# Splitting the combined expert-row gather into separate u-row and v-row rings, with their own gathers, semaphores and waits

A Trainium2 kernel in raw Bass, reviewed for correctness before it was run.

## The reference

~~~python
import math
import jax, jax.numpy as jnp
from jax import lax
import numpy as np
D_MODEL = 1024
BATCH = 1
SEQ = 1024
DEPTH = 1
D_MIX = D_MODEL
SB_HEADS = 8
HEAD_DIM = 64
SB_WIDTH = SB_HEADS * HEAD_DIM
CONV_GROUPS = 8
CONV_WIDTH = D_MIX - SB_WIDTH
CONV_K = 3
SB_BLOCK = 128
N_KEYS = 128
N_EXPERTS = N_KEYS * N_KEYS
PEER_HEADS = 8
PEER_DK = 256
D_HALF = PEER_DK // 2
PEER_TOPK = 16
PEER_CHUNK = 128
EPS = 1e-6
kernel_name = "hymba_sb_conv_peer_block"
def rmsnorm(x, g):
    xf = x.astype(jnp.float32)
    y = xf * lax.rsqrt(jnp.mean(xf * xf, axis=-1, keepdims=True) + EPS)
    return (y * g.astype(jnp.float32)).astype(x.dtype)
def stick_breaking_attention(q, k, v):
    S = q.shape[2]
    scale = 1.0 / math.sqrt(q.shape[-1])
    outs = []
    for i in range(S // SB_BLOCK):
        t0 = i * SB_BLOCK
        L = t0 + SB_BLOCK
        qb = q[:, :, t0:L].astype(jnp.float32)
        kb = k[:, :, :L].astype(jnp.float32)
        vb = v[:, :, :L].astype(jnp.float32)
        z = jnp.einsum('bhqd,bhkd->bhqk', qb, kb) * scale
        t_pos = t0 + jnp.arange(SB_BLOCK)[:, None]
        s_pos = jnp.arange(L)[None, :]
        mask = s_pos < t_pos
        log_1m = jnp.where(mask, jax.nn.log_sigmoid(-z), 0.0)
        suffix = lax.cumsum(log_1m, axis=3, reverse=True) - log_1m
        a = jnp.where(mask, jnp.exp(jax.nn.log_sigmoid(z) + suffix), 0.0)
        outs.append(jnp.einsum('bhqk,bhkd->bhqd', a, vb))
    return jnp.concatenate(outs, axis=2).astype(q.dtype)
def short_gated_conv(gb, gc, hc, conv_w, conv_b):
    S = hc.shape[1]
    u = gc * hc
    up = jnp.pad(u, ((0, 0), (CONV_K - 1, 0), (0, 0)))
    y = sum(conv_w[j] * up[:, j:j + S] for j in range(CONV_K)) + conv_b
    return gb * y
def peer(xn, wq, keys, u_tab, v_tab):
    B, S, D = xn.shape
    xt = xn.reshape(-1, PEER_CHUNK, D)
    def chunk(xc):
        q = (xc @ wq).reshape(PEER_CHUNK, PEER_HEADS, PEER_DK).astype(jnp.float32)
        s1 = jnp.einsum('thd,hnd->thn', q[..., :D_HALF], keys[0].astype(jnp.float32))
        s2 = jnp.einsum('thd,hnd->thn', q[..., D_HALF:], keys[1].astype(jnp.float32))
        v1, i1 = lax.top_k(s1, PEER_TOPK)
        v2, i2 = lax.top_k(s2, PEER_TOPK)
        cand = (v1[..., :, None] + v2[..., None, :]).reshape(PEER_CHUNK, PEER_HEADS, PEER_TOPK * PEER_TOPK)
        cand_idx = (i1[..., :, None] * N_KEYS + i2[..., None, :]).reshape(PEER_CHUNK, PEER_HEADS, PEER_TOPK * PEER_TOPK)
        best, pos = lax.top_k(cand, PEER_TOPK)
        idx = jnp.take_along_axis(cand_idx, pos, axis=-1)
        g = jax.nn.softmax(best, axis=-1)
        u = u_tab[idx]
        act = jax.nn.gelu(jnp.einsum('td,thkd->thk', xc, u))
        w = g.astype(xc.dtype) * act
        return jnp.einsum('thk,thkd->td', w, v_tab[idx])
    return lax.map(chunk, xt).reshape(B, S, D)
def setup_inputs(seed: int = 0) -> dict:
    key = jax.random.key(seed)
    ks = jax.random.split(key, 14)
    f32 = jnp.float32
    nrm = lambda k, shape, s: jax.random.normal(k, shape, f32) * s
    gain = lambda k, shape: 1.0 + 0.02 * jax.random.normal(k, shape, f32)
    return {
        "x": jax.random.normal(ks[0], (BATCH, SEQ, D_MODEL), f32),
        "mix_norm_g": gain(ks[1], (DEPTH, D_MODEL)),
        "w_in": nrm(ks[2], (DEPTH, D_MODEL, 3 * SB_WIDTH + 3 * CONV_WIDTH), D_MODEL ** -0.5),
        "conv_w": nrm(ks[3], (DEPTH, CONV_K, CONV_WIDTH), 0.5),
        "conv_b": nrm(ks[4], (DEPTH, CONV_WIDTH), 0.02),
        "attn_out_g": gain(ks[5], (DEPTH, SB_WIDTH)),
        "conv_out_g": gain(ks[6], (DEPTH, CONV_WIDTH)),
        "w_out": nrm(ks[7], (DEPTH, D_MIX, D_MODEL), D_MIX ** -0.5),
        "ffn_norm_g": gain(ks[8], (DEPTH, D_MODEL)),
        "peer_wq": nrm(ks[9], (DEPTH, D_MODEL, PEER_HEADS * PEER_DK), D_MODEL ** -0.5),
        "peer_keys": nrm(ks[10], (DEPTH, 2, PEER_HEADS, N_KEYS, D_HALF), D_HALF ** -0.5),
        "peer_u": nrm(ks[11], (DEPTH, N_EXPERTS, D_MODEL), D_MODEL ** -0.5),
        "peer_v": nrm(ks[12], (DEPTH, N_EXPERTS, D_MODEL), 0.5),
        "final_norm_g": gain(ks[13], (D_MODEL,)),
    }
def reference(x, mix_norm_g, w_in, conv_w, conv_b, attn_out_g, conv_out_g, w_out,
              ffn_norm_g, peer_wq, peer_keys, peer_u, peer_v, final_norm_g):
    B, S, D = x.shape
    for layer in range(DEPTH):
        h = rmsnorm(x, mix_norm_g[layer])
        proj = h @ w_in[layer]
        q, k, v, gb, gc, hc = jnp.split(proj, 6, axis=-1)
        heads = lambda t: t.reshape(B, S, SB_HEADS, HEAD_DIM).transpose(0, 2, 1, 3)
        o_attn = stick_breaking_attention(heads(q), heads(k), heads(v))
        o_attn = o_attn.transpose(0, 2, 1, 3).reshape(B, S, SB_WIDTH)
        o_conv = short_gated_conv(gb, gc, hc, conv_w[layer], conv_b[layer])
        mixed = jnp.concatenate([rmsnorm(o_attn, attn_out_g[layer]),
                                 rmsnorm(o_conv, conv_out_g[layer])], axis=-1)
        x = x + mixed @ w_out[layer]
        xn = rmsnorm(x, ffn_norm_g[layer])
        x = x + peer(xn, peer_wq[layer], peer_keys[layer], peer_u[layer], peer_v[layer])
    return rmsnorm(x, final_norm_g)
_drawn_inputs = setup_inputs
def setup_inputs(seed=0):
    import zlib
    import numpy as np
    out = dict(_drawn_inputs(seed))
    spreads = {}
    factors = {}
    for name, (base, spread) in spreads.items():
        noise = np.random.default_rng([zlib.crc32(name.encode()), seed]).standard_normal(out[name].shape)
        drawn = base * np.exp(spread * noise) if base else spread * noise
        out[name] = __import__('jax').numpy.asarray(drawn.astype(out[name].dtype))
    for name, factor in factors.items():
        out[name] = (out[name] * factor).astype(out[name].dtype)
    return out
~~~

## The kernel before

This version passed the check below.

Parts that the change does not touch are left out, as marked.

~~~python
from contextlib import ExitStack
import concourse.bass as bass
from concourse import mybir
F32 = mybir.dt.float32
BF16 = mybir.dt.bfloat16
U32 = mybir.dt.uint32
ALU = mybir.AluOpType
ACT = mybir.ActivationFunctionType
AX_X = mybir.AxisListType.X
P = 128
EPS = 1e-6
GELU_CUBE = 0.044715
GELU_SCALE = 1.5957691216057308
LOWEST = -3.0e38
MASKED = -1.0e30
D = 1024
KD = D // P
S = 1024
CHUNKS = S // P
BATCHES = [[0], [1, 2], [3, 4, 5], [6, 7]]
TMAX = max(len(b) for b in BATCHES) * P
HEADS, DH = 8, 64
W = HEADS * DH
JW = W // P
PH, TOPK, NKEYS = 8, 16, 128
LISTS = 2 * PH
SLOTS = PH * TOPK
GROUP = 4
GROUPS = SLOTS // GROUP
EARLY_PARTS = 1
PARTS = 3
RING = 2 * GROUP
PE_COLS = 512
BANKS = 6
WSLOTS = 8
KEYS_STAY = 2
KEEP = 4
# ... lines 38 to 129 left out
COST = {"gate_h": 0.9, "conv_taps": 1.6, "att_soft": 0.8, "att_carry": 0.6, "gain_mix": 1.2, "add_mix": 1.3,
# ... lines 131 to 134 left out
LONG_STEP = 2.0
BY_TOKENS = ("proj", "query", "key_scores", "top_keys", "gate_h", "conv_taps")
# ... lines 137 to 239 left out
    if name == "gate_h":
        return [("proj", args[0], proj_tiles().index(("gc", args[1])))]
    if name == "conv_taps":
        return [("proj", args[0], proj_tiles().index(("gb", args[1])))]
    if name == "att_exp":
        return [("att", args[0])]
    if name == "root_mix":
        return [("sum", args[0])]
    if name == "add_mix":
        return [("out", *args, part) for part in range(2)]
    if name == "store_query":
        return [("query", *args)]
    if name == "top_keys":
        return [("key_scores", *args)]
    return []
def build(nc, x, w_in, w_out, wq, keys, uv, cols_in, g_ffn, g_fin, out):
    line = timeline()
    wide_from = wide_groups(line)
    phases = [("pe", "turn_keys"), ("act", "store_keys")] + [ph[1:] for ph in line if ph[0] == "front"]
    use_no, bank_no, before, freed_by, free_count = {}, {}, {}, {}, {"act": 0, "dve": 0}
    turns, holder = {"all": 0, "att": 0, "mix": 0}, {}
    for eng, name, *args in phases:
        for u in bank_uses(name, args):
            use_no[u] = len(use_no)
            pool_of = "att" if u[0] == "att" else "mix" if u[0] in ("sum", "out", "turn_xn") else "all"
            choice = {"all": range(BANKS), "att": range(2, BANKS), "mix": range(2)}[pool_of]
            bank_no[u] = choice[turns[pool_of] % len(choice)]
            turns[pool_of] += 1
            before[u] = holder.get(bank_no[u])
            holder[bank_no[u]] = u
        for u in bank_frees(name, args):
            free_count[eng] += 1
            freed_by[u] = (eng, free_count[eng])
    per_batch = len(proj_tiles()) + KD + LISTS
    n_tiles = per_batch * len(BATCHES)
    loads = [(name, *args) for _, name, *args in phases if name in ("load_x", "load_x_again")]
    x_loads = {what: i + 1 for i, what in enumerate(loads)}
    searches = [(args[0], args[1]) for _, name, *args in phases if name == "experts"]
    search_no = {what: i + 1 for i, what in enumerate(searches)}
    def found(c, h):
        hs = heads_per_search(batch_of(c))
        return search_no[(c, h // hs * hs)]
    wt_proj = lambda bi, i: bi * per_batch + i
    wt_out = lambda bi, k: bi * per_batch + len(proj_tiles()) + k
    wt_query = lambda bi, t: bi * per_batch + len(proj_tiles()) + KD + t
    att_list = [m for b in BATCHES for c in b for m in att_blocks(c)]
    att_no = {m: i for i, m in enumerate(att_list)}
    carry_no = {m: i + 1 for i, m in enumerate(m for m in att_list if m[2] > 0)}
    with ExitStack() as ctx:
        def sb(name, shape, dt=F32):
            return ctx.enter_context(nc.sbuf_tensor(name, shape, dt))
        def sem(name):
            return ctx.enter_context(nc.semaphore(name))
        ring = sb("ring", [P, RING, 2 * D])
        wpool = sb("wpool", [P, WSLOTS, KD * P])
        kT = sb("kT", [P, JW, S])
        vN = sb("vN", [P, CHUNKS, W])
        hT = sb("hT", [P, KD, TMAX])
        qT = sb("qT", [P, JW, TMAX])
        ocT = sb("ocT", [P, JW, TMAX])
        xb = sb("xb", [P, 2, D])
        xn = sb("xn", [P, 2, D])
        acc = sb("acc", [P, 2, D])
        lt = sb("lt", [P, 2, 512])
        lb = sb("lb", [P, 2, 512])
        rs = sb("rs", [P, 512])
        ab = sb("ab", [P, 2, 512])
        srch = sb("srch", [P, 10 * 4 * TOPK])
        idx = sb("idx", [P, KEEP, SLOTS], U32)
        gate = sb("gate", [P, KEEP, SLOTS])
        cur_idx = sb("cur_idx", [P, RING], U32)
        diag = sb("diag", [P, 2, GROUP, P])
        ident = sb("ident", [P, P])
        neg_tri = sb("neg_tri", [P, P])
# ... lines 314 to 319 left out
        ffn_gain = sb("ffn_gain", [P, D])
        cols = sb("cols", [P, 8 * JW])
        gm = cols[:, 0:KD]
        ga = cols[:, KD:KD + 2 * JW].rearrange("p (a j) -> p a j", a=2)
        cw = cols[:, 4 * JW:7 * JW].rearrange("p (a j) -> p a j", a=3)
        cb = cols[:, 7 * JW:8 * JW]
        tail = sb("tail", [P, JW, 2])
        st = sb("st", [P, 16])
        dots = sb("dots", [P, RING])
        g_sq = sb("g_sq", [P, RING])
        g_xg = sb("g_xg", [P, RING])
        g_cu = sb("g_cu", [P, RING])
        g_ex = sb("g_ex", [P, RING])
        g_de = sb("g_de", [P, RING])
        g_re = sb("g_re", [P, RING])
        g_w = sb("g_w", [P, RING])
        gs = sb("gs", [P, 3, PH])
        hflat = hT[:, :, :].rearrange("p k t -> p (k t)")
        oflat = ocT[:, :, :].rearrange("p k t -> p (k t)")
        xbflat = xb[:, :, :].rearrange("p a d -> p (a d)")
        key_src = ring[:, 0, :].rearrange("p (t n) -> p t n", t=LISTS)
        keys_home = vN[:, CHUNKS // 2:, :].rearrange("p c n -> p (c n)")
        key_dst = keys_home.rearrange("p (t n) -> p t n", t=LISTS)
        hcs = lb[:, 0, :]
        cu = rs[:, 0:TMAX + 2]
        ct = ab[:, 0, :]
        qt_tile = lambda t: qT[:, t % 2, :]
        def tk(c, half, what, h=None):
            lc = BATCHES[batch_of(c)].index(c)
            o = lc * 4 * SLOTS + (2 * half + what) * SLOTS
            v = oflat[:, o:o + SLOTS]
            if h is not None:
                v = v[:, h * TOPK:(h + 1) * TOPK]
            return v
        NPAIR = TOPK * TOPK
        left_pairs = lb[:, :, :].rearrange("p a t -> p (a t)")
# ... lines 356 to 362 left out
        def big(c):
            if c == 0:
                return xn[:, 1, :], acc[:, 1, :]
            return hflat[:, 0:4 * NPAIR], hflat[:, 4 * NPAIR:8 * NPAIR]
        vacc = ctx.enter_context(nc.psum_tensor("vacc", [P, PE_COLS], F32))
        banks = [ctx.enter_context(nc.psum_tensor(f"bank{i}", [P, 512], F32)) for i in range(BANKS)]
        o_ps = ctx.enter_context(nc.psum_tensor("o_ps", [P, 512], F32))
        bank = lambda u: banks[bank_no[u]]
        x2_d = nc.dram_tensor("x2_scratch", (CHUNKS, P, D), F32).ap()
        xn_d = nc.dram_tensor("xn_scratch", (CHUNKS, P, D), F32).ap()
        keys_d = nc.dram_tensor("keys_scratch", (P, LISTS * NKEYS), F32).ap()
# ... lines 374 to 395 left out
        s_sfx = sem("s_sfx")
        s_o = sem("s_o")
        s_sq = sem("s_sq")
        s_gain = sem("s_gain")
        s_r2 = sem("s_r2")
        s_fgain = sem("s_fgain")
        s_xn2 = sem("s_xn2")
        s_spx = sem("s_spx")
        s_tk = sem("s_tk")
        s_gd = sem("s_gd")
        s_ge = sem("s_ge")
        s_exp = sem("s_exp")
        s_chunk = [sem(f"s_chunk{i}") for i in range(2)]
        s_idx = sem("s_idx")
        s_go = sem("s_go")
        s_gat = [sem(f"s_gat{i}") for i in range(RING)]
        s_dot = sem("s_dot")
        s_gsq = sem("s_gsq")
        s_gxg = sem("s_gxg")
        s_gcu = sem("s_gcu")
        s_gex = sem("s_gex")
        s_gde = sem("s_gde")
        s_gre = sem("s_gre")
        s_gw = sem("s_gw")
        s_vd = sem("s_vd")
        s_diag = sem("s_diag")
        s_vp = sem("s_vp")
        s_fsum = sem("s_fsum")
        s_fsq = sem("s_fsq")
        s_fg = sem("s_fg")
        s_y = sem("s_y")
        s_out = sem("s_out")
        block = ctx.enter_context(nc.Block())
        N_SMALL = 8
        BODIES = GROUPS // 2
# ... lines 431 to 436 left out
        def gather_line(eng_group, eng_front, me):
            for kind, *rest in line:
                if kind == "front":
                    if rest[0] == me:
                        eng_front(rest[1], rest[2:])
                elif eng_group is None:
                    continue
                elif kind == "group":
# ... lines 445 to 455 left out
        def _(sp):
            sp.dma_start(cols[:, :], cols_in).then_inc(s_const, 16)
            for half in range(2):
                sp.dma_start(key_src.rearrange("p (h a) d -> p h a d", a=2)[:, :, half, :],
                             keys[0, half].rearrange("h n d -> n h d")).then_inc(s_keyload, 16)
            state = {"x": 0, "w": 0}
            def last_use(n):
# ... lines 463 to 468 left out
            def load_w():
# ... lines 470 to 474 left out
                if i < len(proj_tiles()):
                    kind, j = proj_tiles()[i]
                    col = {"q": 0, "k": 1, "v": 2, "gb": 3, "gc": 4, "hc": 5}[kind] * W + j * P
                    src = w_in[0, :, col:col + P].rearrange("(k p) n -> p k n", p=P)
                    dst = wpool[:, n % WSLOTS, :].rearrange("p (k n) -> p k n", k=KD)
                elif i < len(proj_tiles()) + KD:
                    k = i - len(proj_tiles())
                    src = w_out[0, k * P:(k + 1) * P, :]
                    dst = wpool[:, n % WSLOTS, :]
                else:
                    t = i - len(proj_tiles()) - KD
                    src = wq[0, :, t * P:(t + 1) * P].rearrange("(k p) n -> p k n", p=P)
                    dst = wpool[:, n % WSLOTS, :].rearrange("p (k n) -> p k n", k=KD)
                sp.dma_start(dst, src).then_inc(s_w[n % WSLOTS], 16)
            def front(name, args):
                if name == "load_x":
# ... lines 491 to 494 left out
                    if first_of_batch and c > 0:
                        sp.wait_ge(s_full, use_no[("key_scores", batch_of(c) - 1, LISTS - 1)] + 1)
                    sp.dma_start(xb[:, 0, :], x[0, c * P:(c + 1) * P, :]).then_inc(s_x, 16)
                elif name == "load_x_again":
# ... lines 499 to 516 left out
                elif name == "load_chunk":
# ... lines 518 to 524 left out
                    sp.dma_start(xn[:, c % 2, :], xn_d[c]).then_inc(s_chunk[c % 2], 16)
                    sp.dma_start(acc[:, c % 2, :], x2_d[c]).then_inc(s_chunk[c % 2], 16)
                elif name == "load_final_gain":
                    c, = args
                    sp.wait_ge(s_fsq, c + 1)
                    sp.dma_start(xn[:, c % 2, :], bcast_rows(g_fin)).then_inc(s_fg, 16)
                elif name == "store_y":
                    c, = args
                    sp.wait_ge(s_y, c + 1)
                    sp.dma_start(out[0, c * P:(c + 1) * P, :], acc[:, c % 2, :]).then_inc(s_out, 16)
            def bcast_rows(g):
                return g.rearrange("o d -> (o d)").partition_broadcast(P)
            used = 0
            spill_keys = False
            for kind, *rest in line:
# ... lines 540 to 542 left out
                if eng == "sp":
                    if name == "load_x" and args[0] == 0:
                        front(name, args)
                        while state["w"] < WSLOTS:
                            load_w()
                        sp.dma_start(ffn_gain[:, :], bcast_rows(g_ffn)).then_inc(s_fgain, 16)
                    else:
                        front(name, args)
# ... lines 551 to 554 left out
                if eng == "pe":
                    if name in ("proj", "query"):
                        used += 1
                    if name == "out_proj" and args[1] == 1 and args[0] == BATCHES[batch_of(args[0])][-1]:
                        used += KD
                    while state["w"] < min(n_tiles, used + WSLOTS):
                        load_w()
            sp.wait_ge(s_out, 16 * CHUNKS)
        @block.gpsimd
        def _(pool):
            zeroed = [(ident, 0.0), (neg_tri, -1.0), (keep01, 1.0), (bias_m, 0.0)]
            for t, v in zeroed:
                nc.gpsimd.memset(t[:, :], v).then_inc(s_pool0, 1)
            nc.gpsimd.memset(neg_one[:, :], -1.0).then_inc(s_pool, 1)
            nc.gpsimd.memset(ones[:, :], 1.0).then_inc(s_pool, 1)
            nc.gpsimd.memset(eps[:, :], EPS).then_inc(s_pool, 1)
            nc.gpsimd.iota(iota16[:, :], pattern=[[1, TOPK]], base=0, channel_multiplier=0,
                           allow_small_or_imprecise_dtypes=True).then_inc(s_pool, 1)
            pool.wait_ge(s_pool0, len(zeroed))
            nc.gpsimd.affine_select(out=ident[:, :], in_=ident[:, :], compare_op=ALU.not_equal, fill=1.0, base=0,
                                    pattern=[[-1, P]], channel_multiplier=1).then_inc(s_pool, 1)
            nc.gpsimd.affine_select(out=neg_tri[:, :], in_=neg_tri[:, :], compare_op=ALU.is_ge, fill=0.0, base=0,
                                    pattern=[[-1, P]], channel_multiplier=1).then_inc(s_pool, 1)
            nc.gpsimd.affine_select(out=keep01[:, :], in_=keep01[:, :], compare_op=ALU.is_gt, fill=0.0, base=0,
                                    pattern=[[1, P]], channel_multiplier=-1).then_inc(s_pool, 1)
            nc.gpsimd.affine_select(out=bias_m[:, :], in_=bias_m[:, :], compare_op=ALU.is_gt, fill=MASKED, base=0,
                                    pattern=[[1, P]], channel_multiplier=-1).then_inc(s_pool, 1)
            def group(c, i, q, part, first, last):
                if part:
                    return
                n = i + c * BODIES
                h = (2 * i + q) * GROUP // TOPK if isinstance(i, int) else PH - 1
                pool.wait_ge(s_exp, found(c, h))
                used = (n * 2 + q - 2) * GROUP
                very_first = c == 0 and isinstance(i, int) and i == 0
                if not very_first:
                    pool.wait_ge(s_vd, used + 1)
                sl = slice(q * GROUP, (q + 1) * GROUP)
                nc.gpsimd.tensor_copy(cur_idx[:, sl], idx[:, c % KEEP, bass.ds(i * RING + q * GROUP, GROUP)])\
                    .then_inc(s_idx, 1)
                pool.wait_ge(s_idx, n * 2 + q + 1)
                pool.sem_inc(s_go, 1)
                for s in range(q * GROUP, (q + 1) * GROUP):
                    if not very_first:
                        pool.wait_ge(s_vd, used + s % GROUP + 1)
                        pool.wait_ge(s_vp, used + s % GROUP + 1)
                        pool.sem_inc(s_go, 1)
                    nc.gpsimd.indirect_dma_start(ring[:, s, :], None, uv,
                                                 bass.IndirectOffsetOnAxis(ap=cur_idx[:, s:s + 1], axis=0))\
                        .then_inc(s_gat[s], 16)
            for c, first, count in gather_line(group, None, "pool"):
                with pool.Fori(first, first + count) as i:
                    for q in range(2):
                        for part in range(PARTS):
                            group(c, i, q, part, False, False)
        @block.scalar
        def _(act):
            chain = {"ss": 0, "l": 0}
            def ss(ins):
                chain["ss"] += 1
                ins.then_inc(s_ss, 1)
                act.wait_ge(s_ss, chain["ss"])
            def inv_root(dst, src, n, done):
                ss(nc.scalar.activation(dst, src, ACT.Ln, bias=eps[:, 0:1], scale=1.0 / n))
                nc.scalar.activation(dst, dst, ACT.Exp, scale=-0.5).then_inc(done, 1)
            def group(c, i, q, part, first, last):
                if part == 0:
                    return
                n = i + c * BODIES
                sl = slice(q * GROUP, (q + 1) * GROUP)
                if part == 1:
                    act.wait_ge(s_gcu, n * 2 + q + 1)
# ... lines 627 to 629 left out
                act.wait_ge(s_gw, n * 2 + q + 1)
                for s in range(GROUP):
                    ins = nc.scalar.activation(diag[:, q, s, :], ident[:, :], ACT.Copy,
                                               scale=g_w[:, q * GROUP + s:q * GROUP + s + 1])
                ins.then_inc(s_diag, 1)
            def front(name, args):
# ... lines 636 to 660 left out
                elif name == "store_proj":
# ... lines 662 to 664 left out
                    T = len(chunks) * P
# ... lines 666 to 682 left out
                elif name == "conv_tap2":
                    bi, j = args
                    T = len(BATCHES[bi]) * P
# ... lines 686 to 743 left out
                elif name == "store_query":
                    bi, t = args
                    T = len(BATCHES[bi]) * P
# ... lines 747 to 756 left out
                elif name == "final_root":
                    c, = args
                    act.wait_ge(s_fsum, c + 1)
                    ss(nc.scalar.activation(xn[:, c % 2, :], acc[:, c % 2, :], ACT.Square, accum_out=st[:, 11:12]))
                    ss(nc.scalar.activation(st[:, 12:13], st[:, 11:12], ACT.Ln, bias=eps[:, 0:1], scale=1.0 / D))
                    nc.scalar.activation(st[:, 13:14], st[:, 12:13], ACT.Exp, scale=-0.5).then_inc(s_fsq, 1)
# ... lines 763 to 767 left out
            for c, first, count in gather_line(group, front, "act"):
                with act.Fori(first, first + count) as i:
                    for q in range(2):
                        for part in range(PARTS):
                            group(c, i, q, part, False, False)
        @block.tensor
        def _(pe):
            def take(u):
# ... lines 776 to 781 left out
            def freed(u):
                eng, count = freed_by[u]
                pe.wait_ge(s_act_free if eng == "act" else s_dve_free, count)
            def group(c, i, q, part, first, last):
                if part != 2:
                    return
                n = i + c * BODIES
                if first and c > 0:
                    pe.wait_ge(s_fsum, c)
                wide = is_wide(c, i, q)
                first_wide = wide and 2 * i + q == wide_from[c]
                if first_wide:
                    pe.wait_ge(s_gain, BATCHES[batch_of(c) + 1][-1] + 1)
                pe.wait_ge(s_diag, n * 2 + q + 1)
                for s in range(GROUP):
                    ins = nc.tensor.matmul(vacc[:, :], diag[:, q, s, :], ring[:, q * GROUP + s, D:D + PE_COLS],
                                           start=first and s == 0, stop=last and s == GROUP - 1,
                                           skip_group_check=True)
                    if wide:
                        ins = nc.tensor.matmul(o_ps[:, :], diag[:, q, s, :], ring[:, q * GROUP + s, D + PE_COLS:2 * D],
                                               start=first_wide and s == 0, stop=last and s == GROUP - 1,
                                               skip_group_check=True)
                    ins.then_inc(s_vp, 1)
            def front(name, args):
                if name in ("turn_h", "turn_xn"):
                    c, = args
                    if name == "turn_h":
                        pe.wait_ge(s_hn, c + 1)
                    else:
                        pe.wait_ge(s_xn2, c + 1)
                    for i in range(2):
                        b = take((name, c, i))
                        for k in range(4):
                            ins = nc.tensor.transpose(b[:, k * P:(k + 1) * P],
                                                      xb[:, 1, (4 * i + k) * P:(4 * i + k + 1) * P], ident[:, :])
                        ins.then_inc(s_full, 1)
                elif name == "proj":
# ... lines 819 to 821 left out
                    T = len(chunks) * P
# ... lines 823 to 826 left out
                    if kind == "v":
                        for lc in range(len(chunks)):
                            for k in range(KD):
                                ins = nc.tensor.matmul(b[:, lc * P:(lc + 1) * P], hT[:, k, lc * P:(lc + 1) * P],
                                                       w[:, k * P:(k + 1) * P], start=k == 0, stop=k == KD - 1)
                    else:
                        for k in range(KD):
                            ins = nc.tensor.matmul(b[:, 0:T], w[:, k * P:(k + 1) * P], hT[:, k, 0:T],
                                                   start=k == 0, stop=k == KD - 1)
                    ins.then_inc(s_full, 1)
                elif name == "att_z":
# ... lines 838 to 843 left out
                    for i in range(HEADS // 2):
                        ins = nc.tensor.matmul(b[:, i * P:(i + 1) * P], kT[rows, i, kb * P:(kb + 1) * P],
                                               qT[rows, i, span(c)], start=i == 0, stop=False,
                                               skip_group_check=True)
                    ins.then_inc(s_full, 1)
                elif name == "att_suffix":
# ... lines 850 to 854 left out
                    if kb == c:
                        for i in range(4):
                            nc.tensor.matmul(b[:, i * P:(i + 1) * P], ident[:, :], bias_m[:, :], start=False,
                                             stop=False, skip_group_check=True)
                    else:
                        pe.wait_ge(s_carry, carry_no[(c, half, kb + 1)])
                        nc.tensor.matmul(b[:, :], neg_one[:, :].broadcast_to([P, P]), rs[:, 0:512], start=False, stop=False,
                                         skip_group_check=True)
                    nc.tensor.matmul(b[:, :], neg_tri[:, :], lb[:, n % 2, :], start=False, stop=True,
                                     skip_group_check=True).then_inc(s_sfx, 1)
                elif name == "att_out":
# ... lines 866 to 875 left out
                    for i in range(4):
                        h = 2 * i + half
                        ins = nc.tensor.matmul(o_ps[half * DH:(half + 1) * DH, i * P:(i + 1) * P],
                                               vN[:, kb, h * DH:(h + 1) * DH],
                                               ab[:, att_no[m] % 2, i * P:(i + 1) * P],
# ... lines 881 to 892 left out
                elif name == "out_proj":
                    c, n = args
                    pe.wait_ge(s_gain, c + 1)
                    for part in range(2):
                        b = take(("out", c, n, part))
                        src = (qT, ocT)[part]
                        for j in range(JW):
                            w = w_tile(wt_out(batch_of(c), part * JW + j))
                            ins = nc.tensor.matmul(b[:, :], src[:, j, span(c)], w[:, n * 512:(n + 1) * 512],
                                                   start=j == 0, stop=j == JW - 1)
                        ins.then_inc(s_full, 1)
                elif name == "query":
                    bi, t = args
                    T = len(BATCHES[bi]) * P
# ... lines 907 to 910 left out
                    for k in range(KD):
                        ins = nc.tensor.matmul(b[:, 0:T], w[:, k * P:(k + 1) * P], hT[:, k, 0:T],
                                               start=k == 0, stop=k == KD - 1)
                    ins.then_inc(s_full, 1)
                elif name == "key_scores":
# ... lines 916 to 918 left out
                    elif t == 0:
                        pe.wait_ge(s_keysin, 16 * (bi - KEYS_STAY + 1))
                    keysT = key_dst if bi < KEYS_STAY else xbflat.rearrange("p (t n) -> p t n", t=LISTS)
                    freed(("query", bi, t))
                    b = take(("key_scores", bi, t))
                    for lc in range(len(BATCHES[bi])):
                        ins = nc.tensor.matmul(b[:, lc * P:(lc + 1) * P], qt_tile(t)[:, lc * P:(lc + 1) * P],
                                               keysT[:, t, :], start=True, stop=True)
                    ins.then_inc(s_full, 1)
            pe.wait_ge(s_pool, 8)
            pe.wait_ge(s_keyload, 32)
            for i in range(4):
                b = take(("turn_keys", i))
                for k in range(4):
                    ins = nc.tensor.transpose(b[:, k * P:(k + 1) * P], key_src[:, 4 * i + k, :], ident[:, :])
                ins.then_inc(s_full, 1)
            for c, first, count in gather_line(group, front, "pe"):
# ... lines 936 to 940 left out
        def _(dve):
# ... lines 942 to 951 left out
            def group(c, i, q, part, first, last):
                n = i + c * BODIES
                G = n * 2 + q
                sl = slice(q * GROUP, (q + 1) * GROUP)
                if part == 2:
                    weights(G, sl)
                    if is_wide(c, i, q):
                        dve.sem_inc(s_vd, GROUP)
                    else:
                        add_rows(c, G, q, first)
                    return
                if first and part == 0:
                    dve.wait_ge(s_chunk[c % 2], 32 * (c // 2 + 1))
                half = q * GROUP + part * GROUP // 2
                for s in range(half, half + GROUP // 2):
                    dve.wait_ge(s_gat[s], (n + 1) * 16)
                    ins = nc.vector.tensor_tensor_reduce(out=ring[:, s, 0:D], in0=ring[:, s, 0:D],
                                                         in1=xn[:, c % 2, :], scale=1.0, scalar=0.0, op0=ALU.mult,
                                                         op1=ALU.add, accum_out=dots[:, s:s + 1])
                if part == 0:
                    return
                ins.then_inc(s_dot, 1)
                dve.wait_ge(s_dot, G + 1)
                xx = dots[:, sl]
                nc.vector.tensor_tensor(g_sq[:, sl], xx, xx, ALU.mult).then_inc(s_gsq, 1)
                nc.vector.tensor_tensor(g_xg[:, sl], xx, gate[:, c % KEEP, bass.ds(i * RING + q * GROUP, GROUP)],
                                        ALU.mult).then_inc(s_gxg, 1)
                dve.wait_ge(s_gsq, G + 1)
                nc.vector.scalar_tensor_tensor(out=g_cu[:, sl], in0=g_sq[:, sl], scalar=1.0 / GELU_CUBE, in1=xx,
                                               op0=ALU.add, op1=ALU.mult).then_inc(s_gcu, 1)
            def weights(G, sl):
                dve.wait_ge(s_gex, G + 1)
                nc.vector.tensor_scalar(g_de[:, sl], g_ex[:, sl], 1.0e30, 1.0, ALU.min, ALU.add).then_inc(s_gde, 1)
                dve.wait_ge(s_gde, G + 1)
                nc.vector.reciprocal(g_re[:, sl], g_de[:, sl]).then_inc(s_gre, 1)
                dve.wait_ge(s_gxg, G + 1)
                dve.wait_ge(s_gre, G + 1)
                nc.vector.tensor_tensor(g_w[:, sl], g_xg[:, sl], g_re[:, sl], ALU.mult).then_inc(s_gw, 1)
            def add_rows(c, G, q, first):
                dve.wait_ge(s_gw, G + 1)
                for k in range(GROUP):
                    if not (first and c == 0 and k == 0):
                        dve.wait_ge(s_vd, G * GROUP + k)
                    s = q * GROUP + k
                    nc.vector.scalar_tensor_tensor(out=acc[:, c % 2, PE_COLS:D], in0=ring[:, s, D + PE_COLS:2 * D],
                                                   scalar=g_w[:, s:s + 1], in1=acc[:, c % 2, PE_COLS:D],
                                                   op0=ALU.mult, op1=ALU.add).then_inc(s_vd, 1)
            def front(name, args):
                if name == "gate_h":
                    bi, j = args
                    T = len(BATCHES[bi]) * P
                    u = ("proj", bi, proj_tiles().index(("gc", j)))
                    hc = ("proj", bi, proj_tiles().index(("hc", j)))
                    dve.wait_ge(s_full, use_no[u] + 1)
                    dve.wait_ge(s_act_free, freed_by[hc][1])
                    if bi + j > 0:
                        dve.wait_ge(s_cv, 2 * (bi * JW + j))
                        before = (bi, j - 1) if j else (bi - 1, JW - 1)
                        gb = ("proj", before[0], proj_tiles().index(("gb", before[1])))
                        dve.wait_ge(s_dve_free, freed_by[gb][1])
# ... lines 1012 to 1018 left out
                elif name == "conv_taps":
                    bi, j = args
                    T = len(BATCHES[bi]) * P
# ... lines 1022 to 1064 left out
                elif name == "gain_mix":
                    c, = args
                    dve.wait_ge(s_sq, c + 1)
                    for part, (src, dst) in enumerate(((o_ps[:, :].rearrange("p (j t) -> p j t", j=JW),
                                                        qT[:, :, span(c)]),
                                                       (ocT[:, :, span(c)], ocT[:, :, span(c)]))):
# ... lines 1071 to 1158 left out
                elif name == "gate_start":
# ... lines 1160 to 1163 left out
                    nc.vector.tensor_tensor(gdif[:, 0:n].rearrange("p (h k) -> p h k", h=hs), bv,
                                            bv[:, :, 0:1].broadcast_to([P, hs, TOPK]), ALU.subtract).then_inc(s_gd, 1)
                    nc.vector.tensor_scalar(pos_ab[:, 0:n], pos[:, 0:n], 4, None, ALU.logical_shift_right)
                    count(nc.vector.tensor_scalar(pos_ab[:, n:2 * n], pos[:, 0:n], 15, None, ALU.bitwise_and))
                    for i in range(2):
                        ins = nc.vector.tensor_copy(idx_f[:, i * n:(i + 1) * n],
# ... lines 1170 to 1187 left out
                elif name == "experts":
# ... lines 1189 to 1192 left out
                    if c >= KEEP:
                        dve.wait_ge(s_idx, (c - KEEP + 1) * GROUPS)
                    dve.wait_ge(s_ge, search_no[(c, h0)])
                    ev = gexp[:, 0:n].rearrange("p (h k) -> p h k", h=hs)
# ... lines 1197 to 1204 left out
                elif name == "final_sum":
                    c, = args
                    dve.wait_ge(s_vp, (c + 1) * SLOTS)
                    dve.wait_ge(s_vd, (c + 1) * SLOTS)
                    if c in wide_from:
                        nc.vector.tensor_tensor(acc[:, c % 2, PE_COLS:D], o_ps[:, :], acc[:, c % 2, PE_COLS:D],
                                                ALU.add)
                    nc.vector.tensor_tensor(acc[:, c % 2, 0:PE_COLS], vacc[:, :], acc[:, c % 2, 0:PE_COLS], ALU.add)\
                        .then_inc(s_fsum, 1)
                elif name == "final_scale":
                    c, = args
                    dve.wait_ge(s_fsq, c + 1)
                    dve.wait_ge(s_fg, 16 * (c + 1))
                    nc.vector.scalar_tensor_tensor(out=acc[:, c % 2, :], in0=acc[:, c % 2, :], scalar=st[:, 13:14],
                                                   in1=xn[:, c % 2, :], op0=ALU.mult, op1=ALU.mult).then_inc(s_y, 1)
            nc.vector.memset(tail[:, :, :], 0.0).then_inc(s_tail0, 1)
            for c, first, count in gather_line(group, front, "dve"):
                with dve.Fori(first, first + count) as i:
                    for q in range(2):
                        for part in range(PARTS):
                            group(c, i, q, part, False, False)
_ARGS = ["x", "w_in", "w_out", "peer_wq", "peer_keys", "uv", "cols", "ffn_norm_g", "final_norm_g"]
def kernel(**inputs):
    import numpy as _np
    import concourse.bacc as _bacc
    from concourse.bass_utils import run_bass_kernel_spmd as _run
    nc = _bacc.Bacc("TRN2", target_bir_lowering=False, num_devices=1)
    data = {k: _np.asarray(v) for k, v in inputs.items()}
    data["uv"] = _np.concatenate([data["peer_u"][0], data["peer_v"][0]], axis=1)
    rows = [data["mix_norm_g"], data["attn_out_g"], data["conv_out_g"], data["conv_w"][0], data["conv_b"]]
    data["cols"] = _np.concatenate([r.reshape(-1, P).T for r in rows], axis=1)
    data["final_norm_g"] = data["final_norm_g"].reshape(1, -1)
    arrays, args = {}, []
    for name in _ARGS:
        a = _np.ascontiguousarray(data[name])
        arrays[f"in_{name}"] = a
        args.append(nc.dram_tensor(f"in_{name}", a.shape, mybir.dt.from_np(a.dtype), kind="ExternalInput").ap())
    out = nc.dram_tensor("out", (1, S, D), F32, kind="ExternalOutput").ap()
    build(nc, *args, out)
    r = _run(nc, [arrays], core_ids=[0])
    return r.results[0]["out"]
~~~

## The change

The combined `uv` table and its 2·D-wide ring are replaced by two tables and two rings of the same total size, so the host no longer concatenates `peer_u` and `peer_v`. The u rows of a group are fetched as soon as the dot products have consumed that slot's previous u rows, signalled by `s_dot`. The v rows still wait until PE and DVE have consumed the previous v rows. This lets the u gathers run ahead of the weighted v sums and takes the v transfer off the path to the dot products.

~~~diff
--- before.py
+++ after.py
@@ -251,9 +251,9 @@
         return [("query", *args)]
     if name == "top_keys":
         return [("key_scores", *args)]
     return []
-def build(nc, x, w_in, w_out, wq, keys, uv, cols_in, g_ffn, g_fin, out):
+def build(nc, x, w_in, w_out, wq, keys, u_tab, v_tab, cols_in, g_ffn, g_fin, out):
     line = timeline()
     wide_from = wide_groups(line)
     phases = [("pe", "turn_keys"), ("act", "store_keys")] + [ph[1:] for ph in line if ph[0] == "front"]
     use_no, bank_no, before, freed_by, free_count = {}, {}, {}, {}, {"act": 0, "dve": 0}
@@ -289,9 +289,10 @@
         def sb(name, shape, dt=F32):
             return ctx.enter_context(nc.sbuf_tensor(name, shape, dt))
         def sem(name):
             return ctx.enter_context(nc.semaphore(name))
-        ring = sb("ring", [P, RING, 2 * D])
+        u_ring = sb("u_ring", [P, RING, D])
+        v_ring = sb("v_ring", [P, RING, D])
         wpool = sb("wpool", [P, WSLOTS, KD * P])
         kT = sb("kT", [P, JW, S])
         vN = sb("vN", [P, CHUNKS, W])
         hT = sb("hT", [P, KD, TMAX])
@@ -336,9 +337,9 @@
         gs = sb("gs", [P, 3, PH])
         hflat = hT[:, :, :].rearrange("p k t -> p (k t)")
         oflat = ocT[:, :, :].rearrange("p k t -> p (k t)")
         xbflat = xb[:, :, :].rearrange("p a d -> p (a d)")
-        key_src = ring[:, 0, :].rearrange("p (t n) -> p t n", t=LISTS)
+        key_src = u_ring[:, 0:2, :].rearrange("p s d -> p (s d)").rearrange("p (t n) -> p t n", t=LISTS)
         keys_home = vN[:, CHUNKS // 2:, :].rearrange("p c n -> p (c n)")
         key_dst = keys_home.rearrange("p (t n) -> p t n", t=LISTS)
         hcs = lb[:, 0, :]
         cu = rs[:, 0:TMAX + 2]
@@ -407,9 +408,10 @@
         s_exp = sem("s_exp")
         s_chunk = [sem(f"s_chunk{i}") for i in range(2)]
         s_idx = sem("s_idx")
         s_go = sem("s_go")
-        s_gat = [sem(f"s_gat{i}") for i in range(RING)]
+        s_gatu = [sem(f"s_gatu{i}") for i in range(RING)]
+        s_gatv = [sem(f"s_gatv{i}") for i in range(RING)]
         s_dot = sem("s_dot")
         s_gsq = sem("s_gsq")
         s_gxg = sem("s_gxg")
         s_gcu = sem("s_gcu")
@@ -584,25 +586,30 @@
                     return
                 n = i + c * BODIES
                 h = (2 * i + q) * GROUP // TOPK if isinstance(i, int) else PH - 1
                 pool.wait_ge(s_exp, found(c, h))
-                used = (n * 2 + q - 2) * GROUP
+                G = n * 2 + q
+                used = (G - 2) * GROUP
                 very_first = c == 0 and isinstance(i, int) and i == 0
                 if not very_first:
-                    pool.wait_ge(s_vd, used + 1)
+                    pool.wait_ge(s_dot, G - 1)
                 sl = slice(q * GROUP, (q + 1) * GROUP)
                 nc.gpsimd.tensor_copy(cur_idx[:, sl], idx[:, c % KEEP, bass.ds(i * RING + q * GROUP, GROUP)])\
                     .then_inc(s_idx, 1)
-                pool.wait_ge(s_idx, n * 2 + q + 1)
+                pool.wait_ge(s_idx, G + 1)
                 pool.sem_inc(s_go, 1)
+                for s in range(q * GROUP, (q + 1) * GROUP):
+                    nc.gpsimd.indirect_dma_start(u_ring[:, s, :], None, u_tab,
+                                                 bass.IndirectOffsetOnAxis(ap=cur_idx[:, s:s + 1], axis=0))\
+                        .then_inc(s_gatu[s], 16)
                 for s in range(q * GROUP, (q + 1) * GROUP):
                     if not very_first:
                         pool.wait_ge(s_vd, used + s % GROUP + 1)
                         pool.wait_ge(s_vp, used + s % GROUP + 1)
                         pool.sem_inc(s_go, 1)
-                    nc.gpsimd.indirect_dma_start(ring[:, s, :], None, uv,
+                    nc.gpsimd.indirect_dma_start(v_ring[:, s, :], None, v_tab,
                                                  bass.IndirectOffsetOnAxis(ap=cur_idx[:, s:s + 1], axis=0))\
-                        .then_inc(s_gat[s], 16)
+                        .then_inc(s_gatv[s], 16)
             for c, first, count in gather_line(group, None, "pool"):
                 with pool.Fori(first, first + count) as i:
                     for q in range(2):
                         for part in range(PARTS):
@@ -793,13 +800,14 @@
                 if first_wide:
                     pe.wait_ge(s_gain, BATCHES[batch_of(c) + 1][-1] + 1)
                 pe.wait_ge(s_diag, n * 2 + q + 1)
                 for s in range(GROUP):
-                    ins = nc.tensor.matmul(vacc[:, :], diag[:, q, s, :], ring[:, q * GROUP + s, D:D + PE_COLS],
+                    pe.wait_ge(s_gatv[q * GROUP + s], (n + 1) * 16)
+                    ins = nc.tensor.matmul(vacc[:, :], diag[:, q, s, :], v_ring[:, q * GROUP + s, 0:PE_COLS],
                                            start=first and s == 0, stop=last and s == GROUP - 1,
                                            skip_group_check=True)
                     if wide:
-                        ins = nc.tensor.matmul(o_ps[:, :], diag[:, q, s, :], ring[:, q * GROUP + s, D + PE_COLS:2 * D],
+                        ins = nc.tensor.matmul(o_ps[:, :], diag[:, q, s, :], v_ring[:, q * GROUP + s, PE_COLS:D],
                                                start=first_wide and s == 0, stop=last and s == GROUP - 1,
                                                skip_group_check=True)
                     ins.then_inc(s_vp, 1)
             def front(name, args):
@@ -963,10 +971,10 @@
                 if first and part == 0:
                     dve.wait_ge(s_chunk[c % 2], 32 * (c // 2 + 1))
                 half = q * GROUP + part * GROUP // 2
                 for s in range(half, half + GROUP // 2):
-                    dve.wait_ge(s_gat[s], (n + 1) * 16)
-                    ins = nc.vector.tensor_tensor_reduce(out=ring[:, s, 0:D], in0=ring[:, s, 0:D],
+                    dve.wait_ge(s_gatu[s], (n + 1) * 16)
+                    ins = nc.vector.tensor_tensor_reduce(out=u_ring[:, s, :], in0=u_ring[:, s, :],
                                                          in1=xn[:, c % 2, :], scale=1.0, scalar=0.0, op0=ALU.mult,
                                                          op1=ALU.add, accum_out=dots[:, s:s + 1])
                 if part == 0:
                     return
@@ -992,9 +1000,10 @@
                 for k in range(GROUP):
                     if not (first and c == 0 and k == 0):
                         dve.wait_ge(s_vd, G * GROUP + k)
                     s = q * GROUP + k
-                    nc.vector.scalar_tensor_tensor(out=acc[:, c % 2, PE_COLS:D], in0=ring[:, s, D + PE_COLS:2 * D],
+                    dve.wait_ge(s_gatv[s], (G // 2 + 1) * 16)
+                    nc.vector.scalar_tensor_tensor(out=acc[:, c % 2, PE_COLS:D], in0=v_ring[:, s, PE_COLS:D],
                                                    scalar=g_w[:, s:s + 1], in1=acc[:, c % 2, PE_COLS:D],
                                                    op0=ALU.mult, op1=ALU.add).then_inc(s_vd, 1)
             def front(name, args):
                 if name == "gate_h":
@@ -1222,16 +1231,16 @@
                 with dve.Fori(first, first + count) as i:
                     for q in range(2):
                         for part in range(PARTS):
                             group(c, i, q, part, False, False)
-_ARGS = ["x", "w_in", "w_out", "peer_wq", "peer_keys", "uv", "cols", "ffn_norm_g", "final_norm_g"]
+_ARGS = ["x", "w_in", "w_out", "peer_wq", "peer_keys", "peer_u", "peer_v", "cols", "ffn_norm_g", "final_norm_g"]
 def kernel(**inputs):
     import numpy as _np
     import concourse.bacc as _bacc
     from concourse.bass_utils import run_bass_kernel_spmd as _run
     nc = _bacc.Bacc("TRN2", target_bir_lowering=False, num_devices=1)
     data = {k: _np.asarray(v) for k, v in inputs.items()}
-    data["uv"] = _np.concatenate([data["peer_u"][0], data["peer_v"][0]], axis=1)
+    data["peer_u"], data["peer_v"] = data["peer_u"][0], data["peer_v"][0]
     rows = [data["mix_norm_g"], data["attn_out_g"], data["conv_out_g"], data["conv_w"][0], data["conv_b"]]
     data["cols"] = _np.concatenate([r.reshape(-1, P).T for r in rows], axis=1)
     data["final_norm_g"] = data["final_norm_g"].reshape(1, -1)
     arrays, args = {}, []
~~~

## The check

The check is the build for the chip, then a run in the instruction-level simulator with its race detector on. The run must end, and the outputs must be finite and agree with the reference within bounds. The ways it can end:

A. it passes
B. a data race: two accesses to the same memory (SBUF, PSUM or DRAM) that nothing orders, a PSUM bank conflict among them
C. a semaphore race: a wait that different increments can meet, or an increment or clear that is not ordered with a wait and can change what the wait sees
D. deadlock or hang: instructions wait on each other for ever, whether the build finds the cycle, the simulator stops, or the run times out
E. NaN or inf turns up in an output or on the way
F. wrong values: finite, but they differ from the reference by more than the check allows
G. a read of memory that was never written or still holds another tile's data, or an access out of bounds
H. the build refuses the kernel: no space, an operand or instruction that the hardware rules do not allow, or a check of the builder such as low-precision accumulation
I. the chip stops the program with an error

## The review, before the run

Let G = 2n+q be the group number. `u_ring`, `v_ring`, `cur_idx`, `diag` and the `g_*` vectors are reused every two groups.

**u_ring.** The gather for G overwrites rows that the dots of G-2 read and wrote. `pool.wait_ge(s_dot, G - 1)` means groups 0..G-2 are dotted. `s_dot` rises once per group, on the last of four in-order reductions. Safe.

**v_ring.** Readers are the PE matmuls (`s_vp`) and, in narrow groups, `add_rows` (`s_vd`). The v gather waits for `used + s % GROUP + 1` on both. In wide groups DVE only does `sem_inc(s_vd, GROUP)`, but `s_vp` still covers PE. Safe.

**s_gatu, s_gatv.** Each takes 16 per body, and waits are for (n+1)·16. The next increment of a slot is issued only after its consumers have passed their waits, so two DMAs never share a count. `G // 2` equals n. It is applied to a loop expression, so there is a small risk that the builder does not support it.

**diag, the place that deserves the least trust.** ACT writes `diag[:, q, s, :]` for G after only `act.wait_ge(s_gw, n * 2 + q + 1)`. PE read the same half for G-2. No visible ACT wait names `s_vp`, and the omitted lines in `group` sit in the part 1 branch.

Before the change the order was transitive. The one gather of G waited for `s_vp` of G-2, DVE waited for that gather before its dots, and `s_gw` followed.

Now DVE's dots wait for `s_gatu`, and those gathers are issued before the `s_vp` waits of the same group. Take G=10, q=0:
- Before issuing u(10), Pool has passed the waits of v(9), where used=28, so `s_vp` ≥ 32 and PE is known to be through group 7.
- PE's group 8, the last reader of `diag[:, 0]`, raises `s_vp` to 33..36.
- Pool waits for 33..36 only in the v loop of group 10, after u(10) has gone out.
- DVE can then run dots(10) and `weights(10)`. Its `add_rows(9)` proves only v(9), hence PE group 7.
- `s_gw` reaches 11 and ACT overwrites `diag[:, 0]`.

The wait on `s_gatv` for group 10, which would imply PE group 8, comes in `add_rows`, after `g_w` is published. Nothing in the `group` code orders the ACT write against PE's reads of group 8. PE now also waits for its own v rows, so it can really lag. This can arise from G=2 against G=0 onwards.

**cur_idx.** The copy for G overwrites offsets that the v gathers of G-2 use. The old `s_vd` wait implied that all four gathers had completed. `s_dot` ≥ G-1 proves only that the u gathers finished. If the offset read belongs to the asynchronous DMA, this is a second unordered pair. The Trainium skill's DMA page says only the full completion count shows that a DMA's data has landed, and no such wait precedes the copy.

**g_w, g_xg, dots, g_cu.** Rewriting `g_w` for G waits on `s_gex` ≥ G+1. ACT raises that after its in-order diag writes of G-2, so reuse is ordered. Rewriting `g_xg` for G follows `s_gex` ≥ G from `weights(G-1)`, which implies `s_gw` ≥ G-1. Safe without the gather chain.

**Deadlock.** u(G) needs dots(G-2). v(G) needs the consumers of G-2. Dots(G) need only u(G). Every new wait is implied by the old stronger one, so any schedule the old version ran still works.

**Keys staging.** `u_ring[:, 0:2, :]` is 2·1024 = 16·128 contiguous elements. The first gathers still follow `s_exp`, which depends on the transposed keys. Safe.

**Layouts, capacity, values.** Slices `0:PE_COLS` and `PE_COLS:D` of `v_ring` match the old offsets. SBUF use is unchanged, and eight semaphores are added. The arithmetic is identical.

Chances: A 5%, B 82%, C 2%, D 2%, E 0%, F 2%, G 1%, H 6%, I 0%.
Forecast: B

## The result

The version failed with a data race.

~~~text
RaceCondition: Single-core race (core 0)
WRITE(cur_idx) without proper synchronization with prior op READ(cur_idx) that updates s_gatv0 to 16, but this WRITE only waited on s_gatv0 >= 0.
Prior Instruction I-605 :  PL DMACopy out=[dt.float32@v_ring_set:[[8192, 128], [1, 1024]]] in=[dt.float32@in_peer_v_set:[[1024, 16384], [1, 1024]], dt.uint32@cur_idx_set:[[8, 128], [1, 1]], R[Pool_last_index_603]] queue=qPoolDynamic mode=Copy oob_is_err=True cce_op=AluOpType.bypass single_packet=False ant_dge_precooked=False  update:S[s_gatv0]+=16
Current Instruction I-645 :  PL TensorCopy wait:S[s_dot]>=1 out=[dt.uint32@cur_idx_set:[[8, 128], [1, 4]]] in=[dt.uint32@idx_set+8:[[512, 128], [1, 4]]]  update:S[s_idx]++1
~~~

## The repair

A later version passed the same check. Against the failing version:

~~~diff
--- before.py
+++ after.py
@@ -586,18 +586,20 @@
                     return
                 n = i + c * BODIES
                 h = (2 * i + q) * GROUP // TOPK if isinstance(i, int) else PH - 1
                 pool.wait_ge(s_exp, found(c, h))
                 G = n * 2 + q
                 used = (G - 2) * GROUP
                 very_first = c == 0 and isinstance(i, int) and i == 0
                 if not very_first:
                     pool.wait_ge(s_dot, G - 1)
+                    for s in range(q * GROUP, (q + 1) * GROUP):
+                        pool.wait_ge(s_gatv[s], n * 16)
                 sl = slice(q * GROUP, (q + 1) * GROUP)
                 nc.gpsimd.tensor_copy(cur_idx[:, sl], idx[:, c % KEEP, bass.ds(i * RING + q * GROUP, GROUP)])\
                     .then_inc(s_idx, 1)
                 pool.wait_ge(s_idx, G + 1)
                 pool.sem_inc(s_go, 1)
                 for s in range(q * GROUP, (q + 1) * GROUP):
                     nc.gpsimd.indirect_dma_start(u_ring[:, s, :], None, u_tab,
                                                  bass.IndirectOffsetOnAxis(ap=cur_idx[:, s:s + 1], axis=0))\
                         .then_inc(s_gatu[s], 16)
@@ -629,18 +631,20 @@
                     return
                 n = i + c * BODIES
                 sl = slice(q * GROUP, (q + 1) * GROUP)
                 if part == 1:
                     act.wait_ge(s_gcu, n * 2 + q + 1)
                     nc.scalar.activation(g_ex[:, sl], g_cu[:, sl], ACT.Exp, scale=-GELU_SCALE * GELU_CUBE)\
                         .then_inc(s_gex, 1)
                     return
                 act.wait_ge(s_gw, n * 2 + q + 1)
+                if not (c == 0 and isinstance(i, int) and i == 0):
+                    act.wait_ge(s_vp, (n * 2 + q - 1) * GROUP)
                 for s in range(GROUP):
                     ins = nc.scalar.activation(diag[:, q, s, :], ident[:, :], ACT.Copy,
                                                scale=g_w[:, q * GROUP + s:q * GROUP + s + 1])
                 ins.then_inc(s_diag, 1)
             def front(name, args):
                 if name == "norm_x":
                     c, = args
                     bi = batch_of(c)
                     if c == 0:
@@ -956,18 +960,20 @@
                 dve.wait_ge(s_tk, n_tk[0])
             def tkc(ins):
                 count(ins)
                 passed()
             def group(c, i, q, part, first, last):
                 n = i + c * BODIES
                 G = n * 2 + q
                 sl = slice(q * GROUP, (q + 1) * GROUP)
                 if part == 2:
+                    if not (c == 0 and isinstance(i, int) and i == 0):
+                        dve.wait_ge(s_diag, G - 1)
                     weights(G, sl)
                     if is_wide(c, i, q):
                         dve.sem_inc(s_vd, GROUP)
                     else:
                         add_rows(c, G, q, first)
                     return
                 if first and part == 0:
                     dve.wait_ge(s_chunk[c % 2], 32 * (c // 2 + 1))
                 half = q * GROUP + part * GROUP // 2
~~~

## Which parts matter

Each of these was run through the same check:

- only the part of the repair at lines 595 to 595 (from `sl = slice(q * GROUP, (q + 1) * GROUP)`) of the failing version: failed with a data race ("RaceCondition: Single-core race (core 0) / WRITE(diag) without proper synchronization with prior op READ(diag) which is PE instruction #1087, but this WRITE is only synchronized with PE instructions through #1086. / Prior Instruction I-14373 :  PE Matmult wait:S[s_gatv4]>=192 out=[dt.float32@vacc_set:[[512, 128], [1, 512]]] in=[dt.float32@v_ring_set+4096:[[8192, 128], [1, 512]], dt.float32@diag_set+512:[[1024, 128], [1, 128]]] start_tensor_calc=False stop_tensor_calc=False tile_size=(128, 128) tile_position=(0, 0)  update:S[s_vp]++1")
- only the part of the repair at lines 638 to 638 (from `for s in range(GROUP):`) of the failing version: failed with a data race, as before
- only the part of the repair at lines 965 to 965 (from `weights(G, sl)`) of the failing version: failed with a data race, as before
- the repair without its part at lines 595 to 595 (from `sl = slice(q * GROUP, (q + 1) * GROUP)`) of the failing version: failed with a data race, as before
- the repair without its part at lines 638 to 638 (from `for s in range(GROUP):`) of the failing version: failed with a data race ("RaceCondition: Single-core race (core 0) / WRITE(diag) without proper synchronization with prior op READ(diag) which is PE instruction #1087, but this WRITE is only synchronized with PE instructions through #1086. / Prior Instruction I-14373 :  PE Matmult wait:S[s_gatv4]>=192 out=[dt.float32@vacc_set:[[512, 128], [1, 512]]] in=[dt.float32@v_ring_set+4096:[[8192, 128], [1, 512]], dt.float32@diag_set+512:[[1024, 128], [1, 128]]] start_tensor_calc=False stop_tensor_calc=False tile_size=(128, 128) tile_position=(0, 0)  update:S[s_vp]++1")
- the repair without its part at lines 965 to 965 (from `weights(G, sl)`) of the failing version: passed the check

## Why

**The fault.** `cur_idx` holds the gather offsets of two groups, one per half, so group G's copy overwrites the offsets of group G-2. After the change two sets of DMAs read those offsets, the u gathers and then the v gathers. The copy waits for only one set: `pool.wait_ge(s_dot, G - 1)`.

`s_dot` counts groups whose dot products are done. The dots wait for `dve.wait_ge(s_gatu[s], (n + 1) * 16)`, so `s_dot` proves that a group's u gathers landed and says nothing of the same group's v gathers.

**The message, counted out.** The writer reads `idx_set+8`, and `i * RING + q * GROUP` is 8 at i=1, q=0. With c=0 that is n=1, G=2, which agrees with `wait:S[s_dot]>=1`, since G-1 is 1. The prior gather goes to slot 0 of `v_ring` and takes `s_gatv0` to 16, its first increment, so it belongs to G=0.

Between the two, Pool passes group 1. That group is still `very_first` and has no `s_vd` or `s_vp` waits. The copy of group 2 therefore knows only `s_gatv0 >= 0`. For later groups, the v waits of G-1 prove consumers only through G-3, which is still one group short.

**Why the old code was safe.** The copy waited for `pool.wait_ge(s_vd, used + 1)`. That count rose past `used` only after DVE had dotted group G-2, and the dots waited for all four combined gathers. One completion covered u, v and the offsets.

**The second fault, hidden behind the first.** With only the Pool part of the repair, the run fails with a `diag` race. The PE read named waits for `s_gatv4>=192`, so n+1=12, slot 4, G=23, and `diag_set+512` is the half q=1. The next writer of that half is ACT in G=25.

In the failing version ACT's `diag` copies wait on `s_gw`, which follows dots fed by u gathers, and on no count of PE's. Those gathers are issued before the same group's `s_vp` waits, so the chain proves PE only through G-3, which is 22. The tool's "only synchronized with PE instructions through #1086", one instruction before the first matmul of group 23, fits this.

**The repair.**
- Pool's `pool.wait_ge(s_gatv[s], n * 16)` covers all four slots. Each of these slots has had n v gathers issued, worth 16 each, when group G begins, so the wait is for the v gathers of G-2 to finish. Without this part the first race returns.
- ACT's `act.wait_ge(s_vp, (n * 2 + q - 1) * GROUP)` is four matmul increments for each of groups 0..G-2. Without it the `diag` race appears.
- DVE's `dve.wait_ge(s_diag, G - 1)` is not needed for the check: the repair without it passed. ACT raises `s_gex` for G after its `diag` copies of G-2 in program order, and `weights` already waits for `s_gex`.

The first two parts are real waits on the completion of the reads in question, so they cure both races. Neither alone passes, and the two together do.

**Not settled.** The runs do not show why the `diag` race was reported at group 23 and not earlier. Front phases between groups, many of whose lines are left out, may order the earlier pairs. No run isolates a `diag` race in the unrepaired version, because the `cur_idx` race stops it first.

## On a chip

The `diag` race could do real harm: ACT may overwrite weights that PE has yet to read, which gives wrong sums without an error; this rests on the code and on the Trainium skill's page "Trainium Architecture — The Big Picture", which says engines run independently and only semaphores order them. For `cur_idx`, a v gather that reads its offsets late would fetch the rows of other experts, but nothing shown says when the DMA reads its offsets, so harm there is possible and not established.

## The review in hindsight

The letter was right, and both races were found. What decided it was asking what each old wait on the combined gather had implied, and noticing that a group's `s_dot` no longer proves its v gathers.

The ranking did not match the order of the reports, although both pairs were real. The review gave the least trust to `diag` and left the pair that failed first conditional: "If the offset read belongs to the asynchronous DMA, this is a second unordered pair." The code gave reason to treat it as one. `bass.IndirectOffsetOnAxis(ap=cur_idx[:, s:s + 1], axis=0)` is an operand of the v gather, whose only completion signal is `s_gatv`, and no line of Pool's `group` waits on it. Counting G=2 against G=0 would have put this pair ahead of any `diag` pair.

The sentence "This can arise from G=2 against G=0 onwards" went further than the visible lines allow. The run with only the Pool part reported the `diag` race at group 23, and order from left-out front phases was not excluded.

The claim that `g_w` reuse is already ordered held: the repair without the extra `s_diag` wait passed.

## What to carry to other kernels

When one DMA is split into two with separate semaphores, list everything that the old completion guarded, including the offset tile the DMA reads and buffers on other engines that were ordered only through a chain. Then check for each reuse which of the two new completions its wait proves. Letting a producer run ahead can also remove back-pressure that protected buffers outside the split, such as `diag` here. Each race report here named one pair, and a second race stood behind the first, so trace the remaining reuses before taking one added wait as the whole repair.
